# A change to a kernel

A Trainium2 kernel in raw Bass. Each change is traced through the code before it is run; then its result is given, and at the end why.

## The inputs

From the reference program:

~~~python
D_MODEL = 1024
BATCH = 1
SEQ = 256
DEPTH = 2
CHUNK = 64
N_MIXERS = 2
N_LAYERS_A = (DEPTH + 1) // 2
N_LAYERS_B = DEPTH // 2
A_HEADS = 8
A_HEAD_DIM = 64
A_V_DIM = 2 * A_HEAD_DIM
Q_BLOCK = 128
T5_BUCKETS = 32
T5_MAX_DIST = 1024
B_HEADS = 16
B_HEAD_DIM = D_MODEL // B_HEADS
LEFT_CHUNKS = 8
BAND = (LEFT_CHUNKS + 1) * CHUNK
MAX_REL = 256
N_EXPERTS = 16
N_GROUPS = 4
E_PER_GROUP = N_EXPERTS // N_GROUPS
TOPK_GROUPS = 1
TOP_K = 2
D_FF_EXPERT = 512
NORM_EPS = 1e-6
NEG_INF = -1e30
DEPTH_2 = 1
GRID_W = 64
CTX_LEN = 256
HEAD_DIM = 64
EPS = 1e-6
A_WIDTH = D_MODEL // 4
A_HEADS_2 = A_WIDTH // HEAD_DIM
A_CHUNK = 128
B_WIDTH = D_MODEL // 2
B_HEADS_2 = B_WIDTH // HEAD_DIM
B_KV_HEADS = 2
B_GROUP = B_HEADS_2 // B_KV_HEADS
B_KV_WIDTH = B_KV_HEADS * HEAD_DIM
ROPE_AXIS_DIM = HEAD_DIM // 2
ROPE_BASE = 10000.0
C_WIDTH = D_MODEL // 4
C_HEADS = C_WIDTH // HEAD_DIM
C_CHUNK = 64
MIX_WIDTH = A_WIDTH + B_WIDTH + C_WIDTH
OFF_B = 2 * A_WIDTH
OFF_KV = OFF_B + B_WIDTH
def setup_inputs(seed=0):
    out = dict(first_inputs(seed))
    for name, value in second_inputs(seed + 1).items():
        if name != "x":
            out[name + "_2"] = value
    return out
def setup_inputs(seed=0):
    import zlib
    import numpy as np
    out = dict(_drawn_inputs(seed))
    spreads = {}
    factors = {'norm_mix_g': 4.008,
     'a_q_gain': 5.161,
     'a_k_gain': 3.963,
     'a_subln_g': 2.673,
     'b_q_gain': 8.0,
     'b_k_gain': 8.0,
     'b_rel_bias': 4.716,
     'ctx_2': 4.488,
     'b_mod_2': 3.204,
     'norm1_w_2': 8.0,
     'b_s_2': 8.0,
     'q_norm_w_2': 8.0,
     'k_norm_w_2': 8.0,
     'hgrn_norm_w_2': 8.0,
     'norm2_w_2': 4.99,
     'b_grp_2': 7.396,
     'b_exp_2': 45.439}
    for name, (base, spread) in spreads.items():
        noise = np.random.default_rng([zlib.crc32(name.encode()), seed]).standard_normal(out[name].shape)
        drawn = base * np.exp(spread * noise) if base else spread * noise
        out[name] = __import__('jax').numpy.asarray(drawn.astype(out[name].dtype))
    for name, factor in factors.items():
        out[name] = (out[name] * factor).astype(out[name].dtype)
    return out
~~~

## The kernel

This version passes the check below. Parts that the changes do not touch are left out, as marked.

~~~python
from contextlib import ExitStack
import math
import numpy as np
import concourse.bass as bass
from concourse import mybir
F32 = mybir.dt.float32
I32 = mybir.dt.int32
U32 = mybir.dt.uint32
ALU = mybir.AluOpType
ACT = mybir.ActivationFunctionType
AX = mybir.AxisListType
P = 128
D = 1024
KT = D // P
S = 256
TT = S // P
# ... lines 17 to 22 left out
HEAD = 64
EPS = 1e-6
NEG = -1e30
FAR = -3e38
LAMBDA_INIT = 0.8 - 0.6 * math.exp(-0.3 * 0)
SUB = 16
NSUB = S // SUB
# ... lines 30 to 33 left out
GROUPS = 4
# ... lines 35 to 37 left out
V_GAIN = 216
GAIN_AQ, GAIN_AK, GAIN_BQ, GAIN_BK, GAIN_Q2, GAIN_K2, GAIN_O2, GAIN_SUB = range(V_GAIN, V_GAIN + 8)
N_VEC = V_GAIN + 8
C_ID, C_FLIP, C_TRI, C_ONE = 0, 128, 256, 384
C_SEL = 512
# ... lines 43 to 49 left out
N_CST = C_MOD + 4
C2_SPREAD = 0
# ... lines 52 to 60 left out
    for sl in range(16):
# ... lines 62 to 77 left out
    same = p[:, None] // SUB == p[None, :] // SUB
# ... lines 79 to 91 left out
def make_turn():
    at = {}
    def turn(sem, n=1):
        at[sem.name] = at.get(sem.name, 0) + n
        return at[sem.name]
    return turn
def program(nc, x, c, ada_w, ada_b, norm_mix_g, norm_ffn_g, t5_bias, a_w_qkv, a_q_gain, a_k_gain, a_lambda,
# ... lines 99 to 102 left out
    with ExitStack() as ctx:
        def sb(name, shape, dt=F32):
            return ctx.enter_context(nc.sbuf_tensor(name, shape, dt))
        def sem(name):
            return ctx.enter_context(nc.semaphore(name))
        ring = [sb(f"ring{s}", [P, KT * CHUNK]) for s in range(NSLOT)]
        xT = sb("xT", [P, KT, S])
        hh = sb("hh", [P, KT, 2 * S])
        sq = sb("sq", [P, KT * S])
        cst, cst2 = sb("cst", [P, N_CST]), sb("cst2", [32, N_CST2])
        vec = sb("vec", [P, N_VEC])
        csil = sb("csil", [P, KT, 32])
        modrow = sb("modrow", [P, CHUNK])
        mod = sb("mod", [P, 3, N_MOD])
        modc = sb("modc", [P, 2 * KT])
        gain1, gain2 = sb("gain1", [P, 3, KT]), sb("gain2", [P, 3, KT])
        gainc = sb("gainc", [P, KT])
        qscale = sb("qscale", [P, 4])
        rt, rstd = sb("rt", [P, S]), sb("rstd", [P, S])
        rw, rb = sb("rw", [P, KT, 16]), sb("rb", [P, 16])
# ... lines 123 to 129 stand in the diff
            n = int(np.prod(shape))
            v = arena[:, at:at + n]
            if len(shape) == 2:
                v = v.rearrange("p (a b) -> p a b", a=shape[0])
            elif len(shape) == 3:
                v = v.rearrange("p (a b c) -> p a b c", a=shape[0], b=shape[1])
            elif len(shape) == 4:
                v = v.rearrange("p (a b c d) -> p a b c d", a=shape[0], b=shape[1], c=shape[2])
            return v
        vecrow = view(0, 2, P)
        t5row = arena[0:8, 256:768]
        lamrow = arena[0:1, 768:1024]
        lamtmp = arena[0:1, 1024:1160]
        bucket = arena[0:32, 1160:1672]
        t5b = arena[0:32, 1672:1680]
# ... lines 145 to 152 stand in the diff
        hid, hidT = view(3072, FF), view(3584, FT, 2 * SLOTS)
        gate_act = sq[:, 0:FF]
        y_sel = view(4096, D)
        pick = view(5120, TT, 2 * SLOTS)
        pick_g = view(5376, TT, 2 * SLOTS)
        spread_g = view(5632, S)
        slot_of, gate_of = view(5888, TT, 130), view(6148, TT, 130)
        r0 = 6408
        ctx_tok = view(7300, TT, D)
        ws = view(9348, 4, P)
        bs = arena[0:1, 9860:10372]
        cT = view(10372, KT, S)
# ... lines 165 to 171 stand in the diff
        bsub, lks, qq = view(2056, 2, 2, S), view(3080, 2, 2, S), view(4104, 2, 2, S)
        sc, dm = view(5128, 2, P), view(10752, 4, P)
# ... lines 174 to 179 stand in the diff
        nlk = hh[:, :, S:2 * S]
        lnb = sq[:, :].rearrange("p (a b c) -> p a b c", a=2, b=2)
        oT = hh[:, :, S:2 * S]
        ymix = hh[:, :, 0:S]
        def K(at, n=P, rows=P):
            return cst[0:rows, at:at + n]
        ident, ones = K(C_ID), K(C_ONE)
        bank = [ctx.enter_context(nc.psum_tensor(f"bank{i}", [P, 512], F32)) for i in range(2)]
        pair = [ctx.enter_context(nc.psum_tensor(f"pair{i}", [P, 2, 512], F32)) for i in range(2)]
        b = [bank[0][:, :], bank[1][:, :], pair[0][:, 0, :], pair[0][:, 1, :], pair[1][:, 0, :], pair[1][:, 1, :]]
# ... lines 190 to 194 left out
        t5_row, t5_out, bias_in = sem("t5_row"), sem("t5_out"), sem("bias_in")
        l2_in, out_done = sem("l2_in"), sem("out_done")
        full = [sem(f"slot_full{s}") for s in range(NSLOT)]
        dve_step, act_step = sem("dve_step"), sem("act_step")
        eps_ready, turned, vec_ready, csil_ready = sem("eps_ready"), sem("turned"), sem("vec_ready"), sem("csil_ready")
        x_ready, mod_rows, modrow_ready = sem("x_ready"), sem("mod_rows"), sem("modrow_ready")
        mod_cols, mod_ready = sem("mod_cols"), sem("mod_ready")
# ... lines 202 to 204 left out
        qk_proj, raw_ready, rs_ready, bc_ps, norm_ready = (sem(n) for n in ("qk_proj", "raw_ready", "rs_ready", "bc_ps", "norm_ready"))
        v_proj, v_ready, flip_ps, bias_ready = (sem(n) for n in ("v_proj", "v_ready", "flip_ps", "bias_ready"))
        scores_ps, s_added, max_ready, exp_ready, prob_ready = (sem(n) for n in ("scores_ps", "s_added", "max_ready", "exp_ready", "prob_ready"))
        turn_ps, probT_ready, pv_ps, o_ready = (sem(n) for n in ("turn_ps", "probT_ready", "pv_ps", "o_ready"))
# ... lines 209 to 213 left out
        prod_ready, sc_ps, sc_ready, dm_ready = (sem(n) for n in ("prod_ready", "sc_ps", "sc_ready", "dm_ready"))
# ... lines 215 to 242 left out
        MOD_QK, MOD_ATTN = (range(4, 12), range(20, 28)), (range(12, 20), range(28, 36))
# ... lines 244 to 312 left out
        def _(sp):
# ... lines 314 to 339 left out
            def experts(l):
                E, M = EXPERTS[l], MOE[l]
# ... lines 342 to 377 left out
            sp.dma_start(bias[:, 0:8, :], bass.AP(t5_dram.tensor, 0, [[1, P], [512, 8], [1, S]])).then_inc(bias_in, 16)
# ... lines 379 to 383 left out
            sp.dma_start(bias[:, :, :], bass.AP(b_rel_bias.tensor, 1, [[1, P], [513, 16], [1, S]])).then_inc(bias_in, 16)
# ... lines 385 to 387 left out
            after_experts(1, moe_at[1])
            for n in range(moe_at[1] + NSLOT, moe_at[2]):
                load(n)
            experts(2)
            for t in range(TT):
# ... lines 393 to 398 stand in the diff
        def cols(t):
            return slice(t * P, (t + 1) * P)
        def half(m):
            return slice(m * HEAD, (m + 1) * HEAD)
        def mod_columns(g):
            l, n = divmod(g, 12)
# ... lines 405 to 412 left out
        def update_bank(d, hp, tile):
            return b[2 * tile + hp] if d == 0 else b[6 + hp] if tile == 1 else b[hp]
# ... lines 415 to 423 left out
        def route_layout(E):
            at, r = r0, {}
# ... lines 426 to 443 left out
        def _(pe):
            turn = make_turn()
            mm = nc.tensor.matmul
            def chunk_in(n):
                s = slot_of_chunk(n)
                pe.wait_ge(full[s], turn(full[s], 16))
                return R8[s]
# ... lines 451 to 456 left out
            def mod_turn(g):
                o, width = mod_columns(g)
                pe.wait_ge(modrow_ready, g + 1)
                if g >= 1:
                    pe.wait_ge(mod_ready, g)
# ... lines 462 to 470 left out
            def qkv(l):
                at = qkv_at[l]
                pe.wait_ge(h_ready, turn(h_ready))
                def project(sl):
                    if sl % 4 == 0:
                        project.w = chunk_in(at[sl // 4])
                    for k in range(KT):
                        last = mm(b[sl % 2][:, 0:S], project.w[:, k, cols(sl % 4)], hh[:, k, 0:S],
                                  start=(k == 0), stop=(k == KT - 1))
                    last.then_inc(qk_proj, 1)
                def sums(sl):
                    pe.wait_ge(raw_ready, turn(raw_ready))
                    last = mm(b[2][0:32, 0:S], K(C_SEL + 32 * sl, 32), sq[:, (sl % 8) * S:(sl % 8 + 1) * S],
                              start=(sl == 0), stop=(sl == 15))
                    if sl == 15:
                        last.then_inc(ssq_ps, 1)
                project(0)
                for sl in range(1, 16):
                    project(sl)
                    sums(sl - 1)
                    if sl % 2 == 1:
                        mod_products(MOD_QK[l][sl // 2], b[3])
                    else:
# ... lines 494 to 533 stand in the diff
                    pe.wait_ge(prob_ready, turn(prob_ready))
                    if u >= 1:
# ... lines 536 to 542 stand in the diff
                    if h >= 1:
                        pe.wait_ge(o_ready, 8 * l + h)
                    wide = P // maps
                    for m in range(maps):
                        rows = slice(m * wide, (m + 1) * wide)
                        for kt in range(TT):
                            last = mm(b[7][rows, kt * P:S], v_tok[:, kt, h * P + m * wide:h * P + (m + 1) * wide],
# ... lines 550 to 558 stand in the diff
                    if u % 2 == 0 and u >= 2:
                        mod_turn(MOD_ATTN[l][u // 2 - 1])
                    if u % TT == TT - 1:
                        values(u // TT)
                mod_turn(MOD_ATTN[l][-1])
                pe.wait_ge(o_ready, turn(o_ready, 8))
                if l == 0:
                    for h in range(8):
                        last = mm(b[6][0:16, 0:S], K(C_SEL8 + 16 * h, 16), sq[:, h * S:(h + 1) * S],
                                  start=(h == 0), stop=(h == 7))
                    last.then_inc(ssq_ps, 1)
                    pe.wait_ge(rs_ready, turn(rs_ready))
                    for h in range(8):
                        if h >= 2:
                            pe.wait_ge(norm_ready, turn(norm_ready))
                        at2 = C2_SPREAD + P * h
                        mm(b[4 + h % 2][:, 0:S], cst2[0:16, at2:at2 + P], rstd[0:16, :],
                           start=True, stop=True).then_inc(bc_ps, 1)
                    pe.wait_ge(norm_ready, turn(norm_ready, 2))
# ... lines 578 to 588 left out
            def route(l):
                E = EXPERTS[l]
# ... lines 591 to 677 left out
            def hybrid():
# ... lines 679 to 727 left out
                mm(b[7][0:32, :], K(C_SEL, 32), sq[:, 4 * S:6 * S], start=True, stop=True).then_inc(ssq_ps, 1)
                pe.wait_ge(rs_ready, turn(rs_ready))
                for j in range(4):
                    at2 = C2_SPREAD + P * j
                    last = mm(b[j // 2][:, j % 2 * S:(j % 2 + 1) * S], cst2[0:32, at2:at2 + P], rstd[0:32, :],
                              start=True, stop=True)
                    if j % 2 == 1:
                        last.then_inc(bc_ps, 1)
                mm(b[2], cst2[0:32, C2_SPREAD:C2_SPREAD + P], sq[0:32, 6 * S:8 * S], start=True, stop=True).then_inc(bc_ps, 1)
                for g in range(3):
                    pe.wait_ge(norm_ready, turn(norm_ready))
                    if g < 2:
                        last = mm(b[g], K(C_ROT), q2[:, 2 * g:2 * g + 2, :], start=True, stop=True)
                    else:
                        last = mm(b[2][:, 0:S], K(C_ROT), k2[:, 0:S], start=True, stop=True)
                    last.then_inc(bc_ps, 1)
                pe.wait_ge(norm_ready, turn(norm_ready, 3))
                for g in range(2):
                    mm(b[2 + g], K(C_DUP + P * g), k2, start=True, stop=True).then_inc(bc_ps, 1)
                pe.wait_ge(norm_ready, turn(norm_ready, 2))
# ... lines 748 to 763 stand in the diff
                    if hd >= 2:
                        pe.wait_ge(o_ready, 16 + hd - 1)
                    for kt in range(4):
                        last = mm(b[4 + hd % 2][half(hd % 2), 0:S], vb[:, kt, half(hd // 4)], pT2[:, kt, :],
# ... lines 768 to 776 stand in the diff
                pe.wait_ge(o_ready, 24)
                pe.wait_ge(decays_ready, 2)
                for n in range(4):
                    for kt in range(4):
                        last = nc.tensor.transpose(b[n][:, cols(kt)], LK[:, n // 2, n % 2, cols(kt)], ident)
                    last.then_inc(keys_turned, 1)
                pe.wait_ge(key_tok_ready, 4)
                for d in range(2):
                    for hp in range(2):
                        for c in range(TT):
                            for m in range(2):
                                at5 = (d * 2 + hp) * HEAD
                                last = mm(b[5][half(m), at5:at5 + HEAD], key_tok[:, d, hp, TT + c, half(m)],
                                          vh[:, TT + c, half(2 * hp + m)], start=(c == 0), stop=(c == TT - 1))
                last.then_inc(keys_turned, 1)
                def updates(d, tile):
                    for hp in range(2):
                        for m in range(2):
                            last = mm(update_bank(d, hp, tile)[half(m), :], key_tok[:, d, hp, tile, half(m)],
                                      v_spread[:, tile, 2 * hp + m, :], start=True, stop=True)
# ... lines 797 to 800 left out
                updates(1, 1)
                pe.wait_ge(state_ready, 1)
                for q in range(2 * SUB):
                    d, i = divmod(q, SUB)
                    if q == 10:
                        pe.wait_ge(state_ready, NSUB // 2 + 1)
# ... lines 807 to 818 stand in the diff
                    own = slice(j * SUB, (j + 1) * SUB)
                    for hp in range(2):
                        for m in range(2):
# ... lines 822 to 827 stand in the diff
                        pe.wait_ge(dmT_ready, w - 1)
                    for n in range(4):
                        last = nc.tensor.transpose((b[2], b[0])[w % 2][:, cols(n)], dm[:, n, :], ident)
                    last.then_inc(dm_ps, 1)
                for w in range(len(UNITS)):
                    turn_scores(w)
                for hp in range(2):
                    pe.wait_ge(dmT_ready, 2 * hp + 2)
                    for t in range(TT):
                        for m in range(2):
                            for d in range(2):
                                last = mm(b[7][half(m), hp * S + t * P:hp * S + (t + 1) * P], vh[:, t, half(2 * hp + m)],
# ... lines 840 to 845 left out
                pe.wait_ge(rs_ready, turn(rs_ready))
                for j in range(2):
                    at2 = C2_SPREAD + P * j
                    last = mm(b[5][:, j * S:(j + 1) * S], cst2[0:32, at2:at2 + P], rstd[0:32, :], start=True, stop=True)
                last.then_inc(bc_ps, 1)
# ... lines 851 to 854 left out
            nc.tensor.transpose(b[0][:, P:N_VEC], vecrow[0:rest, 1, :], K(C_ID, rest, rest)).then_inc(vec_ps, 1)
# ... lines 856 to 859 left out
            mm(b[6][:, 0:1], K(C_ONE, P, 1), lamtmp[:, 132:133], start=True, stop=True).then_inc(lam_bc, 1)
# ... lines 861 to 864 left out
            pe.wait_ge(mod_ready, len(MOD_START))
# ... lines 866 to 884 left out
        def _(act):
# ... lines 886 to 889 left out
            def root(src, dst, n, rows=P):
                fn(dst, src, ACT.Sqrt, bias=eps[0:rows, :], scale=1.0 / n).then_inc(rt_ready, 1)
# ... lines 892 to 895 left out
            def mod_copy(g, bank):
                act.wait_ge(mod_rows, g + 1)
                fn(modrow[:, :], bank, ACT.Copy).then_inc(modrow_ready, 1)
            def qkv(l):
                for sl in range(16):
                    act.wait_ge(qk_proj, turn(qk_proj))
                    fn(raw[:, sl, :], b[sl % 2][:, 0:S], ACT.Copy)
                    fn(sq[:, (sl % 8) * S:(sl % 8 + 1) * S], b[sl % 2][:, 0:S], ACT.Square).then_inc(raw_ready, 1)
                    if sl % 2 == 1:
                        mod_copy(MOD_QK[l][sl // 2], b[3])
                act.wait_ge(ssq_ps, turn(ssq_ps))
                root(b[2][0:32, 0:S], rt[0:32, :], HEAD, 32)
                for n in range(2):
                    for t in range(TT):
                        act.wait_ge(v_proj, turn(v_proj))
                        fn(v_tok[:, t, n * 512:(n + 1) * 512], b[t], ACT.Copy).then_inc(v_ready, 1)
            def attention(l):
                maps = 1 if l == 0 else 2
                def exps(u):
# ... lines 915 to 928 stand in the diff
                    fn(probT[:, 0:qt + 1, 0:maps, cols(qt)],
                       b[6][:, 0:(qt + 1) * maps * P].rearrange("p (k m q) -> p k m q", k=qt + 1, m=maps),
                       ACT.Copy).then_inc(probT_ready, 1)
                    if qt == TT - 1:
                        act.wait_ge(pv_ps, turn(pv_ps))
                        last = fn(oT[:, h, :], b[7][:, 0:S], ACT.Copy)
# ... lines 935 to 940 left out
            def route(l):
# ... lines 942 to 945 left out
                for n in range(4):
                    act.wait_ge(h_turned, turn(h_turned))
                    fn(h_tok[:, n // 2, n % 2 * 512:(n % 2 + 1) * 512], b[n], ACT.Copy).then_inc(h_tok_ready, 1)
                if l == 2:
                    act.wait_ge(gap_ready, 1)
                    fn(route_gap_exp, route_gap, ACT.Exp).then_inc(gap_exp, 1)
            def experts(l):
# ... lines 953 to 956 left out
                fn(x_sel[:, 0:4, :], b[0].rearrange("p (k s) -> p k s", k=4), ACT.Copy).then_inc(M["sel_a"], 1)
                with act.Fori(0, n) as i:
# ... lines 959 to 963 left out
                    fn(x_sel[:, 0:4, :], b[0].rearrange("p (k s) -> p k s", k=4), ACT.Copy).then_inc(M["sel_a"], 1)
                    act.wait_ge(M["hid_turned"], i + 1)
                    fn(hidT, b[4].rearrange("p (f s) -> p f s", f=FT), ACT.Copy).then_inc(M["hidT_ready"], 1)
                    act.wait_ge(M["down_a"], i + 1)
                    fn(y_sel[:, 0:512], b[5], ACT.Copy).then_inc(M["y_a"], 1)
                act.wait_ge(M["added"], n * 4 + 2)
            def hybrid():
                for n in range(4):
                    act.wait_ge(turned, turn(turned))
                    fn(cT[:, 2 * n:2 * n + 2, :], b[1 + n].rearrange("p (k t) -> p k t", k=2), ACT.Copy).then_inc(act_step, 1)
                norm(xT[:, :, :])
                act.wait_ge(h_ready, 5)
                act.wait_ge(act_step, 4)
                norm(cT)
                for idx, (n, part) in enumerate(PARTS):
# ... lines 979 to 988 left out
                    elif name in ("zf", "zb"):
                        last = fn(z[:, int(name == "zb"), num, :], o, ACT.Copy)
                    elif name == "vb":
                        last = fn(vb[:, num, :], o[:, 0:P], ACT.Copy)
                    else:
                        last = fn((q2 if name == "q" else vh)[:, num, :], o[:, 0:S], ACT.Copy)
                    last.then_inc(in_ready, 1)
                act.wait_ge(turned, turn(turned))
                fn(wsT, b[4].rearrange("p (h t) -> p h t", h=4), ACT.Copy).then_inc(in_ready, 1)
                act.wait_ge(vm_sums, 1)
                fn(vm_stat[:, 8:16], vm_stat[:, 0:8], ACT.Sqrt, bias=eps[:, :], scale=1.0 / HEAD).then_inc(vm_rt, 1)
                act.wait_ge(in_ready, len(PARTS))
                fn(sq[:, 0:4 * S], q2.rearrange("p j t -> p (j t)"), ACT.Square).then_inc(raw_ready, 1)
                fn(sq[:, 4 * S:6 * S], k2, ACT.Square).then_inc(raw_ready, 1)
                act.wait_ge(ssq_ps, turn(ssq_ps))
                root(b[6][0:32, 0:S], rt[0:32, :], HEAD, 32)
# ... lines 1005 to 1017 stand in the diff
                        act.wait_ge(pv_ps, turn(pv_ps))
                        fn(ymix[half(hd % 2), 2 + hd // 2, :], b[4 + hd % 2][half(hd % 2), 0:S], ACT.Copy).then_inc(o_ready, 1)
                zz = z.rearrange("p a b t -> p (a b t)")
                act.wait_ge(norm_ready, 16 + 8 + 16 + 8)
                fn(sq[:, :], zz, ACT.Abs).then_inc(act_step, 1)
                act.wait_ge(act_step, 5)
                fn(sq[:, :], sq[:, :], ACT.Exp, scale=-1.0).then_inc(act_step, 1)
                act.wait_ge(act_step, 6)
                fn(sq[:, :], sq[:, :], ACT.Ln, bias=1.0).then_inc(ln_ready, 1)
                act.wait_ge(log_ready, 1)
                fn(qq.rearrange("p a b t -> p (a b t)"), bsub.rearrange("p a b t -> p (a b t)"), ACT.Exp).then_inc(decays_ready, 1)
                fn(decay, step, ACT.Exp)
                fn(zz, zz, ACT.Exp).then_inc(decays_ready, 1)
                for n in range(4):
                    act.wait_ge(keys_turned, n + 1)
                    fn(key_tok[:, n // 2, n % 2], b[n].rearrange("p (t k) -> p t k", t=4), ACT.Copy).then_inc(key_tok_ready, 1)
                for q in range(2 * SUB):
                    act.wait_ge(arg_ready, q + 1)
# ... lines 1036 to 1042 stand in the diff
                    act.wait_ge(dm_ps, w + 1)
                    if w >= 2:
                        act.wait_ge(out_ps, 2)
                    fn(dmT[:, w % 2], (b[2], b[0])[w % 2].rearrange("p (n t) -> p n t", n=4), ACT.Copy).then_inc(dmT_ready, 1)
                act.wait_ge(o2_ready, 1)
                fn(osq, o2, ACT.Square).then_inc(o_ready, 1)
# ... lines 1049 to 1052 left out
            fn(t5row, b[5][0:8, :], ACT.Copy).then_inc(t5_row, 1)
            act.wait_ge(vec_ready, 1)
            fn(csil[:, :, 0:N_COND], vec[:, V_C:V_C + N_COND * KT].rearrange("p (a k) -> p k a", k=KT),
               ACT.Silu).then_inc(csil_ready, 1)
            act.wait_ge(lam_step, 1)
            fn(lamtmp[:, 130:132], lamtmp[:, 128:130], ACT.Exp).then_inc(lam_exp, 1)
            for n in range(4):
                act.wait_ge(turned, turn(turned))
                fn(xT[:, 2 * n:2 * n + 2, :], b[1 + n].rearrange("p (k t) -> p k t", k=2), ACT.Copy).then_inc(x_ready, 1)
# ... lines 1062 to 1077 left out
            for n in range(4):
                act.wait_ge(turned, turn(turned))
                fn(sq[:, n * 512:(n + 1) * 512], b[n], ACT.Copy).then_inc(out_tok, 1)
# ... lines 1081 to 1091 left out
        def _(dve):
            turn = make_turn()
            steps = [0]
            tt, ts, stt = nc.vector.tensor_tensor, nc.vector.tensor_scalar, nc.vector.scalar_tensor_tensor
            def then(ins):
                steps[0] += 1
                ins.then_inc(dve_step, 1)
                dve.wait_ge(dve_step, steps[0])
            def mod_add(g):
# ... lines 1101 to 1106 left out
                tt(mod[:, l, 4 * n:4 * n + 4], o[:, :, 0], vec[:, v:v + 4], ALU.add).then_inc(mod_ready, 1)
                dve.wait_ge(mod_ready, g + 1)
                if n == 3:
                    then(stt(gain1[:, l, :], mod[:, l, SC1:SC1 + KT], 1.0, vec[:, V_MIX[l]:V_MIX[l] + KT],
                             ALU.add, ALU.mult))
                    if l == 2:
                        then(stt(gainc[:, :], modc[:, SC1:SC1 + KT], 1.0, vec[:, V_NORM1:V_NORM1 + KT],
                                 ALU.add, ALU.mult))
                if n == 9:
                    then(stt(gain2[:, l, :], mod[:, l, SC2:SC2 + KT], 1.0, vec[:, V_FFN[l]:V_FFN[l] + KT],
                             ALU.add, ALU.mult))
            def norm(src, at, gain, shift):
                dve.wait_ge(rt_ready, turn(rt_ready))
                then(nc.vector.reciprocal(rstd[:, :], rt[:, :]))
                xn = sq[:, :].rearrange("p (k t) -> p k t", k=KT)
                then(tt(xn, src, rstd[:, :].unsqueeze(1).broadcast_to([P, KT, S]), ALU.mult))
                for k in range(KT):
                    last = ts(hh[:, k, at:at + S], xn[:, k, :], gain[:, k:k + 1], shift[:, k:k + 1], ALU.mult, ALU.add)
                last.then_inc(h_ready, 1)
            def head_norms(rows):
                dve.wait_ge(rt_ready, turn(rt_ready))
                nc.vector.reciprocal(rstd[0:rows, :], rt[0:rows, :]).then_inc(rs_ready, 1)
            def qkv(l):
# ... lines 1130 to 1165 stand in the diff
                        last = stt(p0, p1, stat[:, n, 7:8], p0, ALU.mult, ALU.add)
                    else:
                        ts(p0, p0, stat[:, n, 6:7], None, ALU.mult)
# ... lines 1169 to 1177 stand in the diff
                mod_add(MOD_ATTN[l][-1])
                if l == 0:
                    head_norms(16)
                    for h in range(8):
                        dve.wait_ge(bc_ps, turn(bc_ps))
                        stt(oT[:, h, :], oT[:, h, :], qscale[:, 3:4], b[4 + h % 2][:, 0:S],
                            ALU.mult, ALU.mult).then_inc(norm_ready, 1)
            def add_out(l):
                for c in range(KT):
                    dve.wait_ge(out_proj, turn(out_proj))
                    stt(xT[:, c, :], b[2 + c % 4][:, 0:S], mod[:, l, G1 + c:G1 + c + 1], xT[:, c, :],
                        ALU.mult, ALU.add).then_inc(x_attn, 1)
# ... lines 1190 to 1194 left out
            def choose(l, sel, number):
                E = EXPERTS[l]
# ... lines 1197 to 1199 left out
                wide = r["gmask"].unsqueeze(3).broadcast_to([P, TT, GROUPS, E // GROUPS])
# ... lines 1201 to 1212 left out
                tt(route_mask(l), r["hot"][0], r["hot"][1], ALU.add).then_inc(mask_ready, 1)
                dve.wait_ge(mask_ready, turn(mask_ready))
            def route(l):
                E, M = EXPERTS[l], MOE[l]
# ... lines 1217 to 1274 left out
                ts(nit[:, 0:1], r["most"], E / 2.0, E / 2.0, ALU.mult, ALU.add).then_inc(n_ready, 1)
# ... lines 1276 to 1314 left out
            def hybrid():
# ... lines 1316 to 1320 left out
                nc.vector.tensor_reduce(vm_stat[:, 0:8], by_head(vm_sq), AX.X, ALU.add).then_inc(vm_sums, 1)
# ... lines 1322 to 1329 left out
                nc.vector.reciprocal(rstd[0:32, :], rt[0:32, :]).then_inc(rs_ready, 1)
                two = lambda a: a.rearrange("p (j t) -> p j t", j=2)
                for g in range(3):
                    dve.wait_ge(bc_ps, turn(bc_ps))
# ... lines 1334 to 1336 left out
                    else:
                        last = stt(k2, k2, vec[:, GAIN_K2:GAIN_K2 + 1], b[2], ALU.mult, ALU.mult)
                    last.then_inc(norm_ready, 1)
                dve.wait_ge(norm_ready, turn(norm_ready, 16 + 8 + 16 + 3))
                for g in range(3):
                    dve.wait_ge(bc_ps, turn(bc_ps))
                    n = 2 if g < 2 else 1
                    a = q2[:, 2 * g:2 * g + 2, :] if g < 2 else k2[:, 0:S].unsqueeze(1)
                    rot = b[g][:, 0:n * S].rearrange("p (j t) -> p j t", j=n)
                    tmp = sq[:, 0:n * S].rearrange("p (j t) -> p j t", j=n)
                    table = lambda at: K(at, S).unsqueeze(1).broadcast_to([P, n, S])
                    then(tt(tmp, rot, table(C_SIN), ALU.mult))
                    then(tt(a, a, table(C_COS), ALU.mult))
                    tt(a, a, tmp, ALU.add).then_inc(norm_ready, 1)
                    dve.wait_ge(norm_ready, turn(norm_ready))
                for g in range(2):
                    dve.wait_ge(bc_ps, turn(bc_ps))
# ... lines 1354 to 1368 stand in the diff
                then(stt(nlk, z8, 0.0, l8, ALU.max, ALU.add))
                then(stt(z8, z8, 0.0, l8, ALU.min, ALU.subtract))
                one = cst[:, C_ONE:C_ONE + 1].broadcast_to([P, S])
                then(nc.vector.memset(bpad[:, 0, :, 0:1], 0.0))
                then(nc.vector.memset(bpad[:, 1, :, S:S + 1], 0.0))
                then(nc.vector.memset(epad[:, 0, :, S:S + 1], 0.0))
                then(nc.vector.memset(epad[:, 1, :, 0:1], 0.0))
                for hp in range(2):
                    scan = nc.vector.tensor_tensor_scan
                    then(scan(bpad[:, 0, hp, 1:S + 1], one, z[:, 0, hp, 0:S], 0.0, ALU.mult, ALU.add))
                    then(scan(bpad[:, 1, hp, S - 1::-1], one, z[:, 1, hp, S - 1::-1], 0.0, ALU.mult, ALU.add))
                    then(scan(epad[:, 0, hp, S - 1::-1], one, z[:, 0, hp, 2 * S - 1:S - 1:-1], 0.0, ALU.mult, ALU.add))
                    then(scan(epad[:, 1, hp, 1:S + 1], one, z[:, 1, hp, S:2 * S], 0.0, ALU.mult, ALU.add))
# ... lines 1382 to 1402 left out
                def args(q):
                    d, i = divmod(q, SUB)
                    if q >= 4:
                        dve.wait_ge(sc_ps, q - 3)
# ... lines 1407 to 1409 left out
                    tt(pr, bsub[:, d].rearrange("p b (j t) -> p (b j) t", t=SUB)[:, :, seen],
                       key.broadcast_to([P, 2 * NSUB, seen.stop - seen.start]), ALU.add).then_inc(arg_ready, 1)
                def advance(d, n):
# ... lines 1413 to 1416 left out
                    for hp in range(2):
                        at = j % (NSUB // 2) * HEAD
# ... lines 1419 to 1438 left out
                dve.wait_ge(sc_ready, 1)
                for w, (hp, d) in enumerate(UNITS):
# ... lines 1441 to 1445 left out
                    tt(dm.rearrange("p n (j s) -> p n j s", s=SUB), own, mask, ALU.mult).then_inc(dm_ready, 1)
                dve.wait_ge(out_ps, 3)
                then(tt(o2, o2, b[3].rearrange("p (j t) -> p j t", j=2), ALU.add))
                tt(o2, o2, b[7].rearrange("p (j t) -> p j t", j=2), ALU.add).then_inc(o2_ready, 1)
                head_norms(32)
                dve.wait_ge(bc_ps, turn(bc_ps))
# ... lines 1452 to 1458 left out
            nc.vector.tensor_reduce(lamtmp[:, 128:130], lamtmp[:, 0:2 * HEAD].rearrange("p (n d) -> p n d", n=2),
                                    AX.X, ALU.add).then_inc(lam_step, 1)
            dve.wait_ge(vec_ps, 1)
            nc.vector.tensor_copy(vec[:, :], b[0][:, 0:N_VEC]).then_inc(vec_ready, 1)
# ... lines 1463 to 1469 left out
            ts(nlam[:, :], b[6][:, 0:1], -LAMBDA_INIT, None, ALU.add).then_inc(lam_step, 1)
# ... lines 1471 to 1507 left out
~~~

## The check

Each version is built for the chip and then run in the instruction-level simulator with its race detector on. The run must end, and the outputs must be finite and agree with the reference within bounds. A version can fail by a data race, a semaphore race, a deadlock, NaN or inf, wrong values, a read of memory that it has not written, or a refusal by the build. The simulator fills memory that was never written with NaN and refuses most reads of bytes that still belong to an earlier tile. The race detector takes semaphore waits and drains, with what follows from them, as order. Queue order serves between TensorE's matmuls and transposes, except in the row-tile case below; on another engine it does not order a compute instruction's write after an earlier compute instruction's read, whatever the distance. It also counts as data races, when nothing orders them, two engines on one PSUM bank and 32-partition quadrant, reads included; two matmuls from different row tiles of one tiling mode into one bank and quadrant; and two Pool instructions in which different Q7 cores both read or both write the same 16 partitions, the cores being counted from each operand's start partition. A wait on an engine's compute instruction covers its earlier compute instructions. Most reads of SBUF or PSUM bytes last written under another tensor's name are refused, padding included.

## Change 1, to the kernel above

~~~diff
--- before.py
+++ after.py
@@ -123,7 +123,7 @@
         rw2, rb2 = sb("rw2", [P, KT, 36]), sb("rb2", [P, 36])
         eps = sb("eps", [P, 1])
         nlam = sb("nlam", [P, 1])
-        stat = sb("stat", [P, 2, 8])
+        stat = sb("stat", [P, 4, 8])
         nit = sb("nit", [P, 2], I32)
         arena = sb("arena", [P, 13448])
         def view(at, *shape):
@@ -145,8 +145,7 @@
         raw = view(0, 16, S)
         v_tok = view(4096, TT, D)
         bias = view(6144, 16, S)
-        s_sb = view(10240, 2, 2, S)
-        prob = view(11264, 2, 2, S)
+        s_sb = view(10240, 4, 2, S)
         probT = view(12288, 2, 2, S)
         h_tok = view(0, TT, D)
         x_sel = view(2048, KT, 2 * SLOTS)
@@ -165,7 +164,7 @@
         uT, vm = view(0, 2, S), view(512, TT, S)
         q2, k2, vb = view(1024, 4, S), view(2048, 512), view(2560, 4, P)
         wsT = view(3072, 4, P)
-        p2, pT2 = view(3584, 2, 512), view(4608, 4, S)
+        p2, pT2 = view(8704, 4, 512), view(4608, 4, S)
         qh, vh, gs = view(5632, 2, S), view(6144, 4, S), view(7168, 2, S)
         z = view(11400, 2, 2, 2 * S)
         bpad, epad = view(0, 2, 2, 257), view(1028, 2, 2, 257)
@@ -174,6 +173,7 @@
         key_tok = view(8704, 2, 2, 4, P)
         step, decay = view(11264, 2, 2, NSUB), view(11328, 2, 2, NSUB)
         dmT = view(0, 2, 4, P)
+        sc_rows = arena[0:64, 1024:1536]
         kd = view(7680, 2, 512)
         o2, osq = view(7680, 2, S), view(8192, 2, S)
         LK = z
@@ -393,6 +393,8 @@
                 sp.wait_ge(out_tok, 2 * (t + 1))
                 sp.dma_start(out[0, t * P:(t + 1) * P, :], sq[:, t * D:(t + 1) * D]).then_inc(out_done, 16)
             sp.wait_ge(out_done, 16 * TT)
+        score_bank = lambda u: b[2 + u % 4].rearrange("p (m k) -> p m k", m=2)
+        score2_bank = lambda u: b[(0, 1, 6, 7)[u % 4]]
         sums = (b[7], b[4])
         R8 = [ring[s][:, :].rearrange("p (k n) -> p k n", k=KT) for s in range(NSLOT)]
         R4 = [ring[s][:, :].rearrange("p (k n) -> p k n", k=FT) for s in range(NSLOT)]
@@ -494,40 +496,45 @@
                         mod_turn(MOD_QK[l][sl // 2 - 1])
                 sums(15)
                 mod_turn(MOD_QK[l][-1])
-                for n in range(2):
-                    w = chunk_in(at[4 + n])
-                    for t in range(TT):
-                        if n == 1:
-                            pe.wait_ge(v_ready, turn(v_ready))
-                        for k in range(KT):
-                            last = mm(b[t], hh[:, k, cols(t)], w[:, k, :], start=(k == 0), stop=(k == KT - 1))
-                        last.then_inc(v_proj, 1)
-                pe.wait_ge(bias_in, turn(bias_in, 16))
-                pe.wait_ge(mod_ready, MOD_QK[l][-1] + 1)
-                flips = 4 * (l + 1)
-                for n in range(flips):
+                flips = l + 1
+                def flip(n):
                     if n >= 2:
                         pe.wait_ge(bias_ready, turn(bias_ready))
                     mm(b[6 + n % 2], K(C_FLIP), bias[:, 2 * n:2 * n + 2, :], start=True, stop=True).then_inc(flip_ps, 1)
-                pe.wait_ge(rs_ready, turn(rs_ready))
-                for sl in range(16):
-                    if sl >= 2:
-                        pe.wait_ge(norm_ready, turn(norm_ready))
-                    at2 = C2_SPREAD + P * sl
-                    mm(b[4 + sl % 2][:, 0:S], cst2[0:32, at2:at2 + P], rstd[0:32, :],
-                       start=True, stop=True).then_inc(bc_ps, 1)
-                pe.wait_ge(norm_ready, turn(norm_ready, 2))
+                for g in range(4):
+                    n, t = divmod(g, TT)
+                    if t == 0:
+                        w = chunk_in(at[4 + n])
+                    if n == 1:
+                        pe.wait_ge(v_ready, turn(v_ready))
+                    for k in range(KT):
+                        last = mm(b[t], hh[:, k, cols(t)], w[:, k, :], start=(k == 0), stop=(k == KT - 1))
+                    last.then_inc(v_proj, 1)
+                    if g == 0:
+                        pe.wait_ge(bias_in, turn(bias_in, 16))
+                        pe.wait_ge(mod_ready, MOD_QK[l][-1] + 1)
+                        pe.wait_ge(rs_ready, turn(rs_ready))
+                    for f in range(flips):
+                        flip(flips * g + f)
+                    for sl in range(4 * g, 4 * g + 4):
+                        if sl >= 4:
+                            pe.wait_ge(norm_ready, turn(norm_ready))
+                        at2 = C2_SPREAD + P * sl
+                        mm(b[2 + sl % 4][:, 0:S], cst2[0:32, at2:at2 + P], rstd[0:32, :],
+                           start=True, stop=True).then_inc(bc_ps, 1)
+                pe.wait_ge(norm_ready, turn(norm_ready, 4))
                 pe.wait_ge(bias_ready, turn(bias_ready, 2))
                 pe.wait_ge(v_ready, turn(v_ready, 2))
             def attention(l):
                 def scores(u):
                     h, qt = divmod(u, TT)
-                    if u >= 2:
-                        pe.wait_ge(s_added, turn(s_added))
+                    if u >= 4:
+                        pe.wait_ge(s_added, 16 * l + u - 3)
                     for m in range(2):
-                        last = mm(pair[u % 2][:, m, 0:P * (qt + 1)], raw[half(m), h, cols(qt)],
-                                  raw[half(m), 8 + h, 0:P * (qt + 1)], start=True, stop=True)
-                    last.then_inc(scores_ps, 1)
+                        if m == 1:
+                            pe.wait_ge(scores_ps, 32 * l + 2 * u + 1)
+                        mm(score_bank(u)[:, m, 0:P * (qt + 1)], raw[half(m), h, cols(qt)],
+                           raw[half(m), 8 + h, 0:P * (qt + 1)], start=True, stop=True).then_inc(scores_ps, 1)
                 maps = 1 if l == 0 else 2
                 def transposes(u):
                     qt = u % TT
@@ -536,7 +543,7 @@
                         pe.wait_ge(probT_ready, 16 * l + u)
                     for kt in range(qt + 1):
                         for m in range(maps):
-                            last = nc.tensor.transpose(b[6][:, cols(kt * maps + m)], prob[:, u % 2, m, cols(kt)], ident)
+                            last = nc.tensor.transpose(b[6][:, cols(kt * maps + m)], s_sb[:, u % 4, m, cols(kt)], ident)
                     last.then_inc(turn_ps, 1)
                 def values(h):
                     pe.wait_ge(probT_ready, 16 * l + 2 * h + 2)
@@ -550,9 +557,10 @@
                                       probT[:, kt, m, kt * P:S], start=(kt == 0), stop=(kt == TT - 1))
                     last.then_inc(pv_ps, 1)
                 scores(0)
+                scores(1)
                 for u in range(16):
-                    if u < 15:
-                        scores(u + 1)
+                    if u < 14:
+                        scores(u + 2)
                     if u % 2 == 1:
                         mod_products(MOD_ATTN[l][u // 2], b[1])
                     transposes(u)
@@ -748,16 +756,16 @@
                 pe.wait_ge(ymix_ready, 1)
                 def scores(u):
                     hd, qt = divmod(u, TT)
-                    if u >= 2:
-                        pe.wait_ge(exp_ready, 32 + u - 1)
-                    mm(b[u % 2], q2[half(hd % 2), hd // 2, cols(qt)], kd[half(hd % 2), hd // 4, :],
+                    if u >= 4:
+                        pe.wait_ge(exp_ready, 32 + u - 3)
+                    mm(score2_bank(u), q2[half(hd % 2), hd // 2, cols(qt)], kd[half(hd % 2), hd // 4, :],
                        start=True, stop=True).then_inc(scores_ps, 1)
                 def transposes(u):
                     pe.wait_ge(prob_ready, turn(prob_ready))
                     if u >= 2:
                         pe.wait_ge(probT_ready, 32 + u - 1)
                     for kt in range(4):
-                        last = nc.tensor.transpose(b[2 + u % 2][:, cols(kt)], p2[:, u % 2, cols(kt)], ident)
+                        last = nc.tensor.transpose(b[2 + u % 2][:, cols(kt)], p2[:, u % 4, cols(kt)], ident)
                     last.then_inc(turn_ps, 1)
                 def values(hd):
                     pe.wait_ge(probT_ready, 32 + 2 * hd + 2)
@@ -768,9 +776,10 @@
                                   start=(kt == 0), stop=(kt == 3))
                     last.then_inc(pv_ps, 1)
                 scores(0)
+                scores(1)
                 for u in range(16):
-                    if u < 15:
-                        scores(u + 1)
+                    if u < 14:
+                        scores(u + 2)
                     transposes(u)
                     if u % TT == TT - 1:
                         values(u // TT)
@@ -807,12 +816,8 @@
                         updates(1, 0)
                     pe.wait_ge(prod_ready, q + 1)
                     prod = sq[:, q % 4 * 512:(q % 4 + 1) * 512]
-                    for hp in range(2):
-                        for t in range(TT):
-                            at5 = ((d * 2 + hp) * TT + t) * 32 + i
-                            last = mm(b[5][:, at5:at5 + 17:16], prod[:, hp * S + t * P:hp * S + (t + 1) * P],
-                                      K(C_SEL, 2), start=True, stop=True)
-                    last.then_inc(sc_ps, 1)
+                    mm(b[5][32 * d:32 * d + 32, :], K(C_SEL + 32 * i, 32), prod, start=(i == 0), stop=(i == SUB - 1)
+                       ).then_inc(sc_ps, 1)
                     if q >= 1:
                         pe.wait_ge(state_ready, d * (NSUB - 1) + i + 1)
                     j = sub_chunk(d, i)
@@ -822,6 +827,10 @@
                             last = mm(b[4 - d][half(m), hp * S + own.start:hp * S + own.stop], state[half(m), d, hp, i, :],
                                       qq[half(m), d, hp, own], start=True, stop=True)
                 last.then_inc(out_ps, 1)
+                pe.wait_ge(act_step, 7)
+                for n in range(4):
+                    last = nc.tensor.transpose(b[6][:, n * 64:(n + 1) * 64], sc_rows[:, cols(n)], K(C_ID, 64, 64))
+                last.then_inc(sc_ps, 1)
                 def turn_scores(w):
                     pe.wait_ge(dm_ready, w + 1)
                     if w >= 2:
@@ -915,14 +924,16 @@
                     act.wait_ge(max_ready, turn(max_ready))
                     wide = P * (u % TT + 1)
                     for m in range(2):
-                        last = fn(prob[:, u % 2, m, 0:wide], s_sb[:, u % 2, m, 0:wide], ACT.Exp,
-                                  bias=stat[:, u % 2, m:m + 1], accum_out=stat[:, u % 2, 2 + m:3 + m])
+                        sc_ = s_sb[:, u % 4, m, 0:wide]
+                        last = fn(sc_, sc_, ACT.Exp, bias=stat[:, u % 4, m:m + 1],
+                                  accum_out=stat[:, u % 4, 2 + m:3 + m])
                     last.then_inc(exp_ready, 1)
                 exps(0)
+                exps(1)
                 for u in range(16):
                     h, qt = divmod(u, TT)
-                    if u < 15:
-                        exps(u + 1)
+                    if u < 14:
+                        exps(u + 2)
                     if u % 2 == 1:
                         mod_copy(MOD_ATTN[l][u // 2], b[1])
                     act.wait_ge(turn_ps, turn(turn_ps))
@@ -1005,13 +1016,14 @@
                 root(b[7][0:32, :], sq[0:32, 6 * S:8 * S], HEAD, 32)
                 def exps(u):
                     act.wait_ge(max_ready, turn(max_ready))
-                    fn(p2[:, u % 2, :], b[u % 2], ACT.Exp, bias=stat[:, u % 2, 0:1],
-                       accum_out=stat[:, u % 2, 2:3]).then_inc(exp_ready, 1)
+                    fn(p2[:, u % 4, :], score2_bank(u), ACT.Exp, bias=stat[:, u % 4, 0:1],
+                       accum_out=stat[:, u % 4, 2:3]).then_inc(exp_ready, 1)
                 exps(0)
+                exps(1)
                 for u in range(16):
                     hd, qt = divmod(u, TT)
-                    if u < 15:
-                        exps(u + 1)
+                    if u < 14:
+                        exps(u + 2)
                     act.wait_ge(turn_ps, turn(turn_ps))
                     fn(pT2[:, :, cols(qt)], b[2 + u % 2].rearrange("p (k q) -> p k q", k=4), ACT.Copy).then_inc(probT_ready, 1)
                     if qt == TT - 1:
@@ -1036,7 +1048,12 @@
                     pr = prod_of(q)
                     fn(pr, pr, ACT.Exp).then_inc(prod_exp, 1)
                 act.wait_ge(sc_ps, 2 * SUB)
-                fn(sc.rearrange("p a b -> p (a b)"), b[5][:, 0:256], ACT.Copy).then_inc(sc_ready, 1)
+                fn(sc_rows, b[5][0:64, :], ACT.Copy).then_inc(act_step, 1)
+                act.wait_ge(sc_ps, 2 * SUB + 1)
+                for d in range(2):
+                    last = fn(sc[:, d, :].rearrange("p (n m i) -> p n m i", n=4, m=2),
+                              b[6][:, 0:256].rearrange("p (n d i m) -> p n d m i", n=4, d=2, i=SUB)[:, :, d], ACT.Copy)
+                last.then_inc(sc_ready, 1)
                 act.wait_ge(out_ps, 1)
                 fn(o2, b[4].rearrange("p (j t) -> p j t", j=2), ACT.Copy).then_inc(act_step, 1)
                 for w in range(len(UNITS)):
@@ -1130,36 +1147,39 @@
                 for g in MOD_QK[l]:
                     mod_add(g)
                 head_norms(32)
-                flips = 4 * (l + 1)
-                for n in range(flips):
-                    dve.wait_ge(flip_ps, turn(flip_ps))
-                    nc.vector.tensor_copy(bias[:, 2 * n:2 * n + 2, :],
-                                          b[6 + n % 2].rearrange("p (h j) -> p h j", h=2)).then_inc(bias_ready, 1)
-                dve.wait_ge(bias_ready, turn(bias_ready, flips))
-                then(nc.vector.memset(bias[0:64, 0:2 * flips, P + 64:S], NEG))
-                for sl in range(16):
-                    dve.wait_ge(bc_ps, turn(bc_ps))
-                    gain = qscale[:, l:l + 1] if sl < 8 else vec[:, GAIN_AK + 2 * l:GAIN_AK + 2 * l + 1]
-                    stt(raw[:, sl, :], raw[:, sl, :], gain, b[4 + sl % 2][:, 0:S], ALU.mult, ALU.mult).then_inc(norm_ready, 1)
+                flips = l + 1
+                for g in range(4):
+                    for n in range(flips * g, flips * (g + 1)):
+                        dve.wait_ge(flip_ps, turn(flip_ps))
+                        nc.vector.tensor_copy(bias[:, 2 * n:2 * n + 2, :],
+                                              b[6 + n % 2].rearrange("p (h j) -> p h j", h=2)).then_inc(bias_ready, 1)
+                    for sl in range(4 * g, 4 * g + 4):
+                        dve.wait_ge(bc_ps, turn(bc_ps))
+                        gain = qscale[:, l:l + 1] if sl < 8 else vec[:, GAIN_AK + 2 * l:GAIN_AK + 2 * l + 1]
+                        stt(raw[:, sl, :], raw[:, sl, :], gain, b[2 + sl % 4][:, 0:S], ALU.mult, ALU.mult).then_inc(norm_ready, 1)
+                dve.wait_ge(bias_ready, turn(bias_ready, 4 * flips))
+                then(nc.vector.memset(bias[0:64, 0:8 * flips, P + 64:S], NEG))
             def attention(l):
                 def maxima(u):
                     h, qt = divmod(u, TT)
-                    wide, n = P * (qt + 1), u % 2
-                    dve.wait_ge(scores_ps, turn(scores_ps))
+                    wide, n = P * (qt + 1), u % 4
+                    if u >= 4:
+                        dve.wait_ge(turn_ps, 16 * l + u - 3)
+                    dve.wait_ge(scores_ps, turn(scores_ps, 2))
                     by_key = slice(P - qt * P, S)
                     if l == 0:
                         bb = bias[:, h, by_key].unsqueeze(1).broadcast_to([P, 2, wide])
                     else:
                         bb = bias[:, 2 * h:2 * h + 2, by_key]
-                    tt(s_sb[:, n, :, 0:wide], pair[n][:, :, 0:wide], bb, ALU.add).then_inc(s_added, 1)
+                    tt(s_sb[:, n, :, 0:wide], score_bank(u)[:, :, 0:wide], bb, ALU.add).then_inc(s_added, 1)
                     dve.wait_ge(s_added, turn(s_added))
                     then(nc.vector.tensor_reduce(stat[:, n, 4:6], s_sb[:, n, :, 0:wide], AX.X, ALU.max))
                     ts(stat[:, n, 0:2], stat[:, n, 4:6], -1.0, None, ALU.mult).then_inc(max_ready, 1)
                 def weights(u):
-                    wide, n = P * (u % TT + 1), u % 2
+                    wide, n = P * (u % TT + 1), u % 4
                     dve.wait_ge(exp_ready, turn(exp_ready))
                     then(nc.vector.reciprocal(stat[:, n, 6:8], stat[:, n, 2:4]))
-                    p0, p1 = prob[:, n, 0, 0:wide], prob[:, n, 1, 0:wide]
+                    p0, p1 = s_sb[:, n, 0, 0:wide], s_sb[:, n, 1, 0:wide]
                     if l == 0:
                         then(tt(stat[:, n, 7:8], stat[:, n, 7:8], nlam[:, :], ALU.mult))
                         then(ts(p0, p0, stat[:, n, 6:7], None, ALU.mult))
@@ -1169,9 +1189,10 @@
                         last = ts(p1, p1, stat[:, n, 7:8], None, ALU.mult)
                     last.then_inc(prob_ready, 1)
                 maxima(0)
+                maxima(1)
                 for u in range(16):
-                    if u < 15:
-                        maxima(u + 1)
+                    if u < 14:
+                        maxima(u + 2)
                     weights(u)
                     if u % 2 == 1 and u >= 3:
                         mod_add(MOD_ATTN[l][u // 2 - 1])
@@ -1354,15 +1375,16 @@
                     nc.vector.tensor_copy(kd[:, g, :], b[2 + g]).then_inc(norm_ready, 1)
                 def maxima(u):
                     dve.wait_ge(scores_ps, turn(scores_ps))
-                    then(nc.vector.tensor_reduce(stat[:, u % 2, 4:5], b[u % 2], AX.X, ALU.max))
-                    ts(stat[:, u % 2, 0:1], stat[:, u % 2, 4:5], -1.0, None, ALU.mult).then_inc(max_ready, 1)
+                    then(nc.vector.tensor_reduce(stat[:, u % 4, 4:5], score2_bank(u), AX.X, ALU.max))
+                    ts(stat[:, u % 4, 0:1], stat[:, u % 4, 4:5], -1.0, None, ALU.mult).then_inc(max_ready, 1)
                 maxima(0)
+                maxima(1)
                 for u in range(16):
-                    if u < 15:
-                        maxima(u + 1)
+                    if u < 14:
+                        maxima(u + 2)
                     dve.wait_ge(exp_ready, turn(exp_ready))
-                    then(nc.vector.reciprocal(stat[:, u % 2, 6:7], stat[:, u % 2, 2:3]))
-                    ts(p2[:, u % 2, :], p2[:, u % 2, :], stat[:, u % 2, 6:7], None, ALU.mult).then_inc(prob_ready, 1)
+                    then(nc.vector.reciprocal(stat[:, u % 4, 6:7], stat[:, u % 4, 2:3]))
+                    ts(p2[:, u % 4, :], p2[:, u % 4, :], stat[:, u % 4, 6:7], None, ALU.mult).then_inc(prob_ready, 1)
                 dve.wait_ge(ln_ready, 1)
                 z8 = z.rearrange("p a b (h t) -> p (a b h) t", h=2)
                 l8 = sq[:, :].rearrange("p (n t) -> p n t", n=8)
~~~

### Trace

1. The hunks, in order.
- `stat` grows to [P,4,8].
- `s_sb` becomes four slots at arena 10240..12288; `prob` is gone.
- `p2` becomes four slots at 8704..10752.
- New `sc_rows` at arena[0:64, 1024:1536].
- New `score_bank(u)` = `b[2 + u % 4]` viewed as [p, m=2, k=256]; `score2_bank` = b0, b1, b6, b7.
- PE `qkv`: V projection, flips and spreads are interleaved in four groups; the spread banks become b2..b5.
- PE attention `scores`: both halves m go into one bank, two `scores_ps` increments per unit, with a wait between them.
- PE transposes read `s_sb`; lookahead becomes 2.
- PE hybrid scores use `score2_bank`; transposes read `p2[:, u % 4]`.
- The score matmul becomes one accumulation into `b[5][32d:32d+32]`, followed by four transposes into b6.
- ScalarE: in-place exps, lookahead 2, the `sc_rows` copy, two copies into `sc`.
- DVE: interleaved `qkv`, `maxima` and `weights` on four slots, hybrid on four slots.

2. Row tiles in attention `scores`. `raw[half(0)]` and `raw[half(1)]` start at partitions 0 and 64, two row tiles, now into one bank. Unit u increments `scores_ps` to 32l+2u+1 and 32l+2u+2. The line `pe.wait_ge(scores_ps, 32 * l + 2 * u + 1)` before m=1 waits for the m=0 matmul to complete: u=0 waits 1, u=15 at l=1 waits 63. Reuse of a bank at u+4 is guarded by `s_added >= 16l+u-3`, the DVE add of unit u-4, which follows both halves. This is closed.

3. `scores_ps` counts on DVE. Attention uses `turn(scores_ps, 2)`: 2, 4, ..., 64 over two layers. The hybrid then uses `turn(scores_ps)`: 65..80, matching one increment per unit. The counts agree.

4. Bank use of b2..b5 in attention. Mod products use b1, transposes b6, values b7. The banks b2..b5 were last read by the DVE `stt` calls, and `qkv` ends on `pe.wait_ge(norm_ready, turn(norm_ready, 4))`: 12 single turns plus 4 gives 16. `mod_turn` writes the columns from `mod_columns`, whose bank is in left-out lines.

5. PE `qkv` interleave. The spread for sl=0 writes b2, where ScalarE's `root` read; `rs_ready` follows `rt_ready`, and it is waited at g=0. sl=1 writes b3, read by `mod_copy`; the `mod_ready` wait covers it. `v_ready` is waited at g=2 (1) and g=3 (2), then +2 gives 4. For l=1, flips 0..7 wait `bias_ready` for n≥2 six times, plus 2 gives 8. DVE order per group is flips and then norms, the same as PE, so no cycle forms. The memset of `bias` follows all copies, each of which follows its flip.

6. In-place `s_sb`. `maxima(u)` overwrites slot u%4 after `turn_ps >= 16l+u-3`, the transposes of unit u-4 in this layer. DVE issues `maxima(u+2)` before `weights(u)`, needing transposes(u-2), which need only `weights(u-2)`: already issued. `exps(u)` waits `max_ready`, and `weights` waits `exp_ready`. `stat[:, n, 2:4]` written by exps(u+4) follows maxima(u+4), whose increment covers the earlier reciprocal of unit u. The range ends at 12288, where `probT` starts. Nothing is open here.

7. Hybrid `p2` at 8704..10752. ScalarE writes slot u%4 in exps(u+4), issued in iteration u+2, after it waited `turn_ps` for unit u+1 in iteration u+1; that covers the transposes that read the slot. `kd` ends at 7680+1024 = 8704, with no overlap. `cT` (10372 onward) and `ws`, `bs` overlap p2; their printed users come before the q/k norms that the scores wait on. `key_tok` at 8704 is written after `keys_turned`, which follows `o_ready >= 24`.

8. Hybrid banks b6, b7 for scores(2), scores(3). ScalarE's `root` reads of b6 and b7 precede the norm chain that PE waited on. Reuse waits `exp_ready >= 32+u-3`, exps(u-4); the DVE max read precedes it through `max_ready`. These banks are ordered.

9. The accumulation into `b[5][32*d:32*d+32, :]`. d=0 uses quadrant 0 and d=1 quadrant 1, each with its own start flag. The Trainium skill, "PSUM — Partial Sum Buffer", states that groups in different quadrants of one bank are independent. Earlier state values in b5 were already overwritten at these points, after the same `state_ready` waits. `K(C_SEL + 32*i, 32)` is the selector that `sums(sl)` uses; the row order 2i+m that `(n d i m)` assumes depends on left-out constants. ScalarE reads `b[5][0:64, :]` after `sc_ps >= 32`, and all 64 partitions were written.

10. The `act_step` count. Four `cT` copies give 4, Abs gives 5, Exp gives 6, matching the waits for 5 and 6. The new `sc_rows` copy gives 7, and PE waits `act_step >= 7`. The `o2` copy gives 8, where it previously gave 7. Does anything wait for 7 to mean `o2` is written? DVE does `then(tt(o2, o2, b[3]...))` after `out_ps >= 3`. That count follows `dmT_ready`, incremented by ScalarE copies issued after the `o2` copy, so a wait on them covers it. The `o2` add is ordered without `act_step`. Other waits on it would be in left-out lines.

11. The write of `sc_rows`, arena 1024..1536, overlaps `bpad` (0..1028) and `epad` (1028..2056). Their DVE readers precede the products, since the ScalarE write follows `sc_ps >= 32`, which follows `prod_ready` 32 from DVE. `dmT` occupies 0..1024 and does not overlap.

12. The new transposes write `b[6][:, 0:256]`. `update_bank(1, 0, 1)` is `b[6]`, written by `updates(1, 1)` and read by DVE `advance` for d=1. PE waited `state_ready >= 15+i+1`, up to 31 at q=31, and `>= 9` at q=10 before `updates(1, 0)`. The tile-1 updates serve the first half of the backward chain, and the last value waited, 31, lies past them. The transposes use K=64 from partition 0, all four the same row tile, and earlier b6 writers were separated by semaphores. ScalarE reads b6 after `sc_ps >= 33`.

13. A cycle through the new PE wait? PE waits `act_step >= 7`; ScalarE needs only `sc_ps >= 32`, raised inside the loop before it. ScalarE then waits 33 and `out_ps >= 1`, both raised by PE earlier than `turn_scores`. DVE waits on `sc_ps` use q-3 ≤ 28. No cycle forms.

14. Layout of `sc`. The old layout was column ((d·2+hp)·2+t)·32 + m·16 + i. The new destination `sc[:, d]` is (n=hp·2+t, m, i), and the source column n·64 + d·32 + 2i+m. Transpose n takes prod columns n·128, equal to hp·S + t·P. The layouts match, and the operands have three free dimensions.

15. Weighing. No fault was traced to a failure. The riskiest new access is the second row-tile matmul into one `score_bank`, closed by `pe.wait_ge(scores_ps, 32 * l + 2 * u + 1)`; next come the b6 transposes, closed by the `state_ready` waits. The forecast is a pass.

Verdict before the run: it passes the check (chance of passing: 66 in 100).

### Result

The version passed the check.

## Why change 1 passed

A near version failed with a data race:

~~~text
PsumBankConflict: PSUM bank conflict (core 0): PE WRITE(pair0) and the earlier PE WRITE(pair0) both use PSUM bank 2, partitions 0-31, and nothing orders them: the earlier instruction is PE instruction #369 and engine PE is only synchronized with PE instructions through #368. PSUM collision: two Tensor Engine matmuls from different row tiles (stationary operands at SBUF partitions 0 and 64, tiling mode 64x128) write the same PSUM bank quadrant (partitions 0-127 and 0-127) without ordering. The PE array runs different row tiles of one tiling mode concurrently; on trn2 this is NRT error 1004 (PSUM_COLLISION) at 4 or more fp32 columns per matmul and silently wrong sums at 1-2 columns.
[cut]
~~~

From that version to this one:

~~~diff
--- before.py
+++ after.py
@@ -532,7 +532,8 @@
                         pe.wait_ge(s_added, 16 * l + u - 3)
                     for m in range(2):
-                        last = mm(score_bank(u)[:, m, 0:P * (qt + 1)], raw[half(m), h, cols(qt)],
-                                  raw[half(m), 8 + h, 0:P * (qt + 1)], start=True, stop=True)
-                    last.then_inc(scores_ps, 1)
+                        if m == 1:
+                            pe.wait_ge(scores_ps, 32 * l + 2 * u + 1)
+                        mm(score_bank(u)[:, m, 0:P * (qt + 1)], raw[half(m), h, cols(qt)],
+                           raw[half(m), 8 + h, 0:P * (qt + 1)], start=True, stop=True).then_inc(scores_ps, 1)
                 maps = 1 if l == 0 else 2
                 def transposes(u):
@@ -1165,5 +1166,5 @@
                     if u >= 4:
                         dve.wait_ge(turn_ps, 16 * l + u - 3)
-                    dve.wait_ge(scores_ps, turn(scores_ps))
+                    dve.wait_ge(scores_ps, turn(scores_ps, 2))
                     by_key = slice(P - qt * P, S)
                     if l == 0:
~~~

The weakest place is attention `scores`. In the kernel before the change, the two halves went to `pair[u % 2][:, m, ...]`, one bank per m, so the two matmuls never shared a bank. The new `score_bank(u)` puts both halves into one bank, `b[2 + u % 4]`, while the stationary operands `raw[half(0)]` and `raw[half(1)]` start at partitions 0 and 64.

The deciding rule is in the message and in the Trainium skill, "PSUM — Partial Sum Buffer", and the two agree: matmuls from different row tiles of one tiling mode must not write one bank and quadrant at once, and queue order does not separate them.

The near version issued both matmuls back to back and incremented only on `last`. Its message names two PE writes to `pair0`, stationary partitions 0 and 64, with PE synchronized only through #368 against the earlier #369. These are likely the m=0 and m=1 matmuls of `scores(0)`, since `score_bank(0)` is `b[2]`, which is `pair[0][:, 0, :]`.

The passing version increments on each matmul and places `pe.wait_ge(scores_ps, 32 * l + 2 * u + 1)` before m=1: value 1 at l=0, u=0, and 63 at l=1, u=15. DVE's `turn(scores_ps, 2)` follows the doubled count, 2 to 64, so `maxima` reads after both halves. The chip: not run.

The trace in hindsight. The forecast was right, and step 2 decided it: it found the two row tiles in one bank and the wait that the near version lacked. No step's conclusion is found false. Step 6 said too much with "need only `weights(u-2)`", since the transposes also wait on `probT_ready`, and step 7 left out `ctx_tok` (7300..9348), which overlaps `p2` too; the run ended and passed, so neither mattered. Steps 4, 9 and 10 named left-out lines: the `mod_columns` bank, the `C_SEL` constants, other waits on `act_step`. Steps 7, 11 and 12 rested on left-out lines too: the last readers of `cT`, `ws` and `bs`, the readers of `bpad` and `epad`, and the b6 reads in `advance`, whose tile order was inferred. The pass settles these for the simulator, including the row order 2i+m, since the values agreed with the reference.

To carry over. When a change packs matmul outputs that had separate PSUM banks into one bank and quadrant, compare the start partitions of their stationary operands; if they differ in one tiling mode, look for a wait that covers the first matmul, or an explicit drain, before the second, and recount every consumer of a semaphore that gains increments.
